# A change to a kernel

A Trainium2 kernel in raw Bass for eight cores. Each change is traced through the code before it is run; then its result is given, and at the end why.

## The inputs

From the reference program:

~~~python
D_MODEL = 2048
BATCH = 8
SEQ = 2048
DEPTH = 1
D_ATT = D_MODEL // 2
ATT_HEAD_DIM = 128
N_ATT_HEADS = D_ATT // ATT_HEAD_DIM
Q_BLOCK = 128
D_SSD = D_MODEL
SSD_HEAD_DIM = 64
N_SSD_HEADS = D_SSD // SSD_HEAD_DIM
SSD_GROUPS = 8
D_STATE = 128
CONV_K = 4
CHUNK = 128
D_XBC = D_SSD + 2 * SSD_GROUPS * D_STATE
D_MIX = D_ATT + D_SSD
PROJ_SIZES = (D_ATT, D_ATT, D_ATT, N_ATT_HEADS, D_ATT, D_SSD, D_XBC, N_SSD_HEADS)
D_PROJ = sum(PROJ_SIZES)
NORM_EPS = 1e-5
kernel_name = "fox_ssd_parallel_heads_deepnorm"
def setup_inputs(seed: int = 0) -> dict:
    key = jax.random.key(seed)
    ks = jax.random.split(key, 12)
    beta = (8.0 * DEPTH) ** -0.25
    x = jax.random.normal(ks[0], (BATCH, SEQ, D_MODEL), jnp.float32)
    w_in = jax.random.normal(ks[1], (DEPTH, D_MODEL, D_PROJ), jnp.float32) * D_MODEL ** -0.5
    b_forget = 2.0 + 0.5 * jax.random.normal(ks[2], (DEPTH, N_ATT_HEADS), jnp.float32)
    conv_w = jax.random.normal(ks[3], (DEPTH, CONV_K, D_XBC), jnp.float32) * CONV_K ** -0.5
    conv_b = 0.02 * jax.random.normal(ks[4], (DEPTH, D_XBC), jnp.float32)
    dt0 = jnp.exp(jax.random.uniform(ks[5], (DEPTH, N_SSD_HEADS), jnp.float32,
                                     math.log(1e-3), math.log(1e-1)))
    dt_bias = dt0 + jnp.log(-jnp.expm1(-dt0))
    a_log = jnp.log(jax.random.uniform(ks[6], (DEPTH, N_SSD_HEADS), jnp.float32, 1.0, 16.0))
    d_skip = 1.0 + 0.1 * jax.random.normal(ks[7], (DEPTH, N_SSD_HEADS), jnp.float32)
    ssd_norm_w = 1.0 + 0.1 * jax.random.normal(ks[8], (DEPTH, D_SSD), jnp.float32)
    w_out = jax.random.normal(ks[9], (DEPTH, D_MIX, D_MODEL), jnp.float32) * (D_MIX ** -0.5) * beta
    ln_g = 1.0 + 0.1 * jax.random.normal(ks[10], (DEPTH, D_MODEL), jnp.float32)
    ln_b = 0.02 * jax.random.normal(ks[11], (DEPTH, D_MODEL), jnp.float32)
    return {"x": x, "w_in": w_in, "b_forget": b_forget, "conv_w": conv_w, "conv_b": conv_b,
            "dt_bias": dt_bias, "a_log": a_log, "d_skip": d_skip, "ssd_norm_w": ssd_norm_w,
            "w_out": w_out, "ln_g": ln_g, "ln_b": ln_b}
~~~

## The kernel

This version passes the check below. Parts that the changes do not touch are left out, as marked.

~~~python
import math
import numpy as np
import ml_dtypes
import concourse.bass as bass
import concourse.mybir as mybir
from concourse.bass_utils import run_bass_kernel_spmd
F32 = mybir.dt.float32
BF16 = mybir.dt.bfloat16
I32 = mybir.dt.int32
AF = mybir.ActivationFunctionType
ALU = mybir.AluOpType
L = 2048
D = 2048
# ... lines 14 to 20 left out
class Buf:
    __slots__ = ("name", "w", "r", "excl")
    def __init__(self, name, excl=False):
        self.name = name
        self.w = None
        self.r = {}
        self.excl = excl
class Prog:
# ... lines 29 to 36 left out
    def _sem(self, key):
        if key not in self.cnt:
            self.cnt[key] = 0
            self.sem_order.append(key)
# ... lines 41 to 75 left out
    def op(self, eng, fn, reads=(), writes=(), signal=True):
# ... lines 77 to 89 left out
        self.ops[eng].append((waits, fn, (eng, 1) if signal else None))
        return tok
    def dma(self, eng, pairs, key, reads=(), writes=(), **kw):
# ... lines 93 to 95 left out
        for i, (o, a) in enumerate(pairs):
            def fn(e, o=o, a=a):
                return e.dma_start(out=o, in_=a, **kw)
            self.ops[eng].append((waits if i == 0 else {}, fn, (key, 16)))
# ... lines 100 to 105 left out
    def wait_all(self, eng, toks):
# ... lines 107 to 112 left out
        self.ops[eng].append((waits, None, None))
# ... lines 114 to 117 left out
    def emit(self):
        nc = self.nc
        from contextlib import ExitStack
# ... lines 121 to 141 left out
def inherit(news, olds):
    for n in news:
        for o in olds:
            for k, v in list(o.r.items()) + ([o.w] if o.w else []):
                if n.r.get(k, 0) < v:
                    n.r[k] = v
class Mem:
# ... lines 149 to 157 left out
    def alloc(self, shape, dtype, name="t"):
        esz = 2 if dtype == BF16 else 4
        nbytes = int(np.prod(shape[1:])) * esz
        off = (self.cur + 31) // 32 * 32
        self.offs[name] = off
        assert off + nbytes <= self.top, "SBUF overflow %s need %d at %d top %d" % (name, nbytes, off, self.top)
        self.cur = off + nbytes
        self.peak = max(self.peak, self.cur)
        self.n += 1
        return self.nc.alloc_sbuf_tensor_at("%s_%s%d" % (name, self.tag, self.n), list(shape), dtype, offset=off)
# ... lines 168 to 172 left out
def slab_plan():
# ... lines 174 to 180 left out
    plan.append(("fd", fd))
    for hp in range(4):
        plan.append(("vz%d" % hp, list(range(V0 + hp * 256, V0 + (hp + 1) * 256))
                     + list(range(ZA0 + hp * 256, ZA0 + (hp + 1) * 256))))
        for h in (2 * hp, 2 * hp + 1):
            plan.append(("qk%d" % h, list(range(Q0 + h * 128, Q0 + (h + 1) * 128))
                         + list(range(K0 + h * 128, K0 + (h + 1) * 128))))
    for g in range(8):
        plan.append(("z%d" % g, list(range(ZS0 + g * 256, ZS0 + (g + 1) * 256))))
        plan.append(("xs%d" % g, list(range(XBC0 + g * 256, XBC0 + (g + 1) * 256))))
        plan.append(("bc%d" % g, list(range(XBC0 + 2048 + g * 128, XBC0 + 2048 + (g + 1) * 128))
                     + list(range(XBC0 + 3072 + g * 128, XBC0 + 3072 + (g + 1) * 128))))
    offs = {}
    o = 0
    for name, cols in plan:
        offs[name] = (o, len(cols))
        o += 16 * len(cols)
# ... lines 198 to 204 stand in the diff
    for n, w in CP_FIELDS:
        offs[n] = (o, w)
        o += w
    return offs, o
def make_wpack(w_in):
    plan, offs, tot = slab_plan()
    wp = np.zeros((128, tot), np.float32)
    for name, cols in plan:
        o, W = offs[name]
        blk = np.zeros((D, W), np.float32)
        idx = np.array(cols)
        ok = idx >= 0
        blk[:, ok] = w_in[:, idx[ok]]
        wp[:, o:o + 16 * W] = blk.reshape(16, 128, W).transpose(1, 0, 2).reshape(128, 16 * W)
    return wp
def make_cpack(b_forget, conv_w, conv_b, dt_bias, a_log, d_skip, ssd_norm_w, ln_g, ln_b):
    offs, tot = cp_layout()
    cp = np.zeros((128, tot), np.float32)
    def put(name, arr):
        o, w = offs[name]
        cp[:, o:o + w] = arr
    put("ident", np.eye(128, dtype=np.float32))
    s = np.arange(128)[:, None]
    l = np.arange(128)[None, :]
    maskT = np.where(l >= s, 0.0, NEG).astype(np.float32)
    put("mask4", np.tile(maskT, (1, 4)))
    put("ones", np.ones((128, 512), np.float32))
    s127 = np.zeros((128, 128), np.float32)
    s127[127] = 1.0
    put("sel127", s127)
    selA = np.zeros((128, 8, 128), np.float32)
# ... lines 236 to 238 left out
    put("selAneg", selA.reshape(128, -1))
    pr = np.zeros((128, 3), np.float32)
# ... lines 241 to 246 left out
    put("prm3", pr)
    put("dskip", np.tile(d_skip[None, :], (128, 1)))
    put("normw", np.tile(ssd_norm_w[None, :], (128, 1)))
    put("lng", np.tile(ln_g[None, :], (128, 1)))
    put("lnb", np.tile(ln_b[None, :], (128, 1)))
    cbg = np.zeros((128, 512), np.float32)
# ... lines 253 to 264 stand in the diff
                           3072 + np.arange(g * 128, (g + 1) * 128)])
def make_convdg(conv_w):
    dgs = np.zeros((8, 128, 3, 4, 128), np.float32)
    r = np.arange(128)
    for g in range(8):
        wg = conv_w[:, group_channels(g)].reshape(4, 4, 128)
        for j in range(3):
            for k in range(4):
                dgs[g, r, j, k, r] = wg[k, j]
    return dgs.reshape(8, 128, 1536)
def build_program(dbg=False, phases=3):
# ... lines 276 to 278 left out
    x_tok = nc.dram_tensor("x_tok", [L, D], F32, kind="ExternalInput").ap()
    xT = nc.dram_tensor("xT", [D, L], F32, kind="ExternalInput").ap()
    wpack = nc.dram_tensor("wpack", [128, wtot], F32, kind="ExternalInput").ap()
    w_out = nc.dram_tensor("w_out", [3072, D], F32, kind="ExternalInput").ap()
    cpack = nc.dram_tensor("cpack", [128, ctot], F32, kind="ExternalInput").ap()
    out = nc.dram_tensor("out", [L, D], F32, kind="ExternalOutput").ap()
# ... lines 285 to 289 left out
    wob = nc.dram_tensor("wob", [128, 24, D], BF16, kind="Internal").ap()
# ... lines 291 to 299 left out
    mem = Mem(nc, nc.sbuf_base, nc.sbuf_top)
# ... lines 301 to 307 left out
    def MM(outap, lhsT, rhs, start, stop, reads, writes, signal=None):
        if signal is None:
            signal = stop
        return p.op("pe", lambda e: e.matmul(outap, lhsT, rhs, start=start, stop=stop), reads, writes, signal)
    def TR(outap, in_, ident, reads, writes, signal=True):
        return p.op("pe", lambda e: e.transpose(outap, in_, ident), reads, writes, signal)
    def ACT(outap, in_, func, reads, writes, bias=None, scale=1.0, accum=None):
        def fn(e):
            kw = {}
            if bias is not None:
                kw["bias"] = bias
            if accum is not None:
                kw["accum_out"] = accum
            return e.activation(out=outap, in_=in_, func=func, scale=scale, **kw)
        return p.op("act", fn, reads, writes)
    def TT(eng, outap, in0, in1, op, reads, writes):
        return p.op(eng, lambda e: e.tensor_tensor(out=outap, in0=in0, in1=in1, op=op), reads, writes)
    def TS(eng, outap, in0, s1, s2, op0, op1, reads, writes):
        def fn(e):
            if s2 is None:
                return e.tensor_scalar(out=outap, in0=in0, scalar1=s1, scalar2=None, op0=op0)
            return e.tensor_scalar(out=outap, in0=in0, scalar1=s1, scalar2=s2, op0=op0, op1=op1)
        return p.op(eng, fn, reads, writes)
    def STT(eng, outap, in0, scalar, in1, op0, op1, reads, writes):
        return p.op(eng, lambda e: e.scalar_tensor_tensor(out=outap, in0=in0, scalar=scalar, in1=in1,
                                                          op0=op0, op1=op1), reads, writes)
    def CPY(eng, outap, in_, reads, writes):
        if eng == "act":
            return p.op("act", lambda e: e.copy(out=outap, in_=in_), reads, writes)
        return p.op(eng, lambda e: e.tensor_copy(out=outap, in_=in_), reads, writes)
    b_xT = [[Buf("xT%d_%d" % (q, i)) for i in range(16)] for q in range(4)]
    xT_bf = mem.alloc([128, 4, 16, 512], BF16, "xT_bf")
    w_bf = nc.alloc_sbuf_tensor_at("w_out_bf", [128, 16, D], BF16, offset=(mem.base + 31) // 32 * 32)
    b_w = [Buf("w%d" % i) for i in range(24)]
    def xtile(kc, t):
        return xT_bf[:, t // 4, kc, (t % 4) * 128:(t % 4 + 1) * 128]
    w_v = w_out.rearrange("(kb p) n -> p kb n", p=128)
    ident_bf = mem.alloc([128, 128], BF16, "ident_bf")
    mask4_bf = mem.alloc([128, 512], BF16, "mask4")
    ident_f = mem.alloc([128, 128], F32, "ident_f")
    ones_f = mem.alloc([128, 128], F32, "ones_f")
# ... lines 349 to 355 stand in the diff
    offs_of = mem.offs
    b_prm = Buf("prm")
    slabs = [mem.alloc([128, 16, 256], BF16, "slab%d" % i) for i in range(2)]
    b_slab = [Buf("slab%d" % i) for i in range(2)]
    nb_tok = mem.alloc([128, 16, 32], F32, "nb_tok")
    dt_tok = mem.alloc([128, 16, 32], F32, "dt_tok")
    ea_tok = mem.alloc([128, 16, 32], F32, "ea_tok")
    cd_bc = mem.alloc([128, 32, 16], F32, "cd_bc")
    totc = mem.alloc([128, 16], F32, "totc")
    dtde = mem.alloc([128, 16, 32], F32, "dtde")
    b_ssdc = Buf("ssdc")
# ... lines 367 to 369 left out
    def SILU2(outap, psum_ap, reads, writes, in_view=None, tt_view=None):
# ... lines 371 to 375 left out
        STT("dve", outap, tv, 1.0, pv, ALU.add, ALU.mult, [b_tt[k]] + list(reads), writes)
    p.dma("pool", [(ident_bf[:, :], cp("ident"))], "constbf", writes=[b_const])
    p.dma("sp", [(ident_f[:, :], cp("ident")), (ones_f[:, :], cp("ones", 0, 128)), (prm[:, 0:3], cp("prm3")),
                 ], "constf", writes=[b_const, b_prm])
    b_dsk = Buf("dskip")
    p.dma("sp", [(dskip[:, :], cp("dskip"))], "dskip", writes=[b_dsk])
    TS("dve", dskip[:, :], dskip[:, :], 0.5, None, ALU.mult, None, [], [b_dsk])
# ... lines 383 to 394 left out
    qT = [mem.alloc([128, L], BF16, "qT0")]
# ... lines 396 to 398 left out
    b_q = [Buf("q%d" % i) for i in range(3)]; b_k = [Buf("k%d" % i) for i in range(3)]
    b_gz = [Buf("gz%d" % i) for i in range(2)]; b_vp = [Buf("vp%d" % i) for i in range(2)]
# ... lines 401 to 425 left out
    def vz_evac(bk, hp, t):
        vs, k = hp % 2, t % 2
        CPY("act", vp[vs][:, t, :, 0:128], banks[bk][:, 0:256].rearrange("p (a b) -> p a b", a=2),
            [bkb[bk]], [b_vp[vs]])
        ACT(ttb[k][:, 0:256], banks[bk][:, 256:512], AF.Tanh, [bkb[bk]], [b_tt[k]], scale=0.5)
        STT("dve", gz[vs][:, t, :], ttb[k][:, 0:256], 1.0, banks[bk][:, 256:512], ALU.add, ALU.mult,
            [b_tt[k], bkb[bk]], [b_gz[vs]])
# ... lines 433 to 435 left out
    def qk_evac(bk, h, j, g4):
        hs = h % 3
        if j == 0:
            ACT(qT[hs][:, g4 * 512:(g4 + 1) * 512], banks[bk][:, :], AF.Copy, [bkb[bk]], [b_q[hs]], scale=SCALE)
        else:
            CPY("dve", kT[hs][:, g4 * 512:(g4 + 1) * 512], banks[bk][:, :], [bkb[bk]], [b_k[hs]])
# ... lines 442 to 476 left out
    SP = mem.alloc([128, L], F32, "SP")
# ... lines 478 to 480 left out
    s127 = mem.alloc([128, 128], F32, "s127")
# ... lines 482 to 488 left out
    b_F = Buf("Fst"); b_Gtok = Buf("Gtok"); b_s127 = Buf("s127"); b_dG = Buf("dG"); b_cbg = Buf("cbg")
# ... lines 490 to 547 left out
    def start_fd(q):
# ... lines 549 to 552 left out
        ACT(SP[:, q * 512:(q + 1) * 512], banks[bk][:, :], AF.Exp, [bkb[bk], b_prm], [b_SP],
            bias=prm[:, 3:4], scale=prm[:, 1:2])
# ... lines 555 to 605 left out
    def gen_dt():
        bk = nextP()
        for c in range(16):
            TR(banks[bk][:, c * 32:(c + 1) * 32], dt0[0:32, c * 128:(c + 1) * 128], ident_f[0:32, 0:32],
               [b_dt0, b_const], [bkb[bk]], signal=(c == 15))
        CPY("dve", fl(dt_tok), banks[bk][:, :], [bkb[bk]], [b_dtt])
        yield
        TS("dve", dt0[0:32, :], dt0[0:32, :], prm[0:32, 4:5], None, ALU.mult, None, [b_prm], [b_dt0])
        yield
        for c in range(16):
            p.op("dve", lambda e, c=c: e.tensor_tensor_scan(
                out=dt0[0:32, c * 128:(c + 1) * 128], data0=ones_f[0:32, 0:1].to_broadcast([32, 128]),
                data1=dt0[0:32, c * 128:(c + 1) * 128], initial=0.0, op0=ALU.mult, op1=ALU.add),
                 [b_const], [b_dt0])
            if c % 4 == 3:
                yield
# ... lines 622 to 626 left out
        p.dma("sp", [(fl(cd_bc), tot_d.rearrange("h c -> (h c)").unsqueeze(0).to_broadcast([128, 512]))], "tot",
              reads=[b_totd], writes=[b_tot])
        yield
        bk = nextP()
        for c in range(16):
            TR(banks[bk][:, c * 32:(c + 1) * 32], dt0[0:32, c * 128:(c + 1) * 128], ident_f[0:32, 0:32],
               [b_dt0, b_const], [bkb[bk]], signal=(c == 15))
        CPY("dve", fl(ea_tok), banks[bk][:, :], [bkb[bk]], [b_at])
        yield
        TT("dve", dtde[:, :, :], cd_bc[:, :, :].rearrange("p h c -> p c h"), ea_tok[:, :, :], ALU.subtract,
           [b_tot, b_at], [b_ssdc])
        ACT(fl(cd_bc), fl(cd_bc), AF.Exp, [b_ssdc], [b_tot])
        yield
        ACT(fl(dtde), fl(dtde), AF.Exp, [b_ssdc], [b_ssdc])
        TS("dve", fl(dt_tok), fl(dt_tok), 0.5, None, ALU.mult, None, [], [b_dtt])
        TT("dve", fl(dtde), fl(dtde), fl(dt_tok), ALU.mult, [b_dtt], [b_ssdc])
        yield
        TS("dve", fl(nb_tok), fl(dt_tok), 1e-18, None, ALU.max, None, [b_dtt], [b_dta])
        ACT(fl(nb_tok), fl(nb_tok), AF.Ln, [b_dta], [b_dta])
        yield
        TT("dve", fl(nb_tok), fl(nb_tok), fl(ea_tok), ALU.subtract, [b_dta, b_at, b_tot], [b_ssdc])
        ACT(fl(ea_tok), fl(ea_tok), AF.Exp, [b_at, b_ssdc], [b_ssdc])
        TS("dve", fl(ea_tok), fl(ea_tok), 0.5, None, ALU.mult, None, [], [b_ssdc])
        inherit([b_q[2], b_k[2]], [b_dt0])
        yield
# ... lines 652 to 654 left out
    if phases >= 1:
        gz.append(mem.alloc([128, 16, 256], F32, "gz1"))
        vp.append(mem.alloc([128, 16, 2, 130], BF16, "vp1"))
# ... lines 658 to 662 left out
        dq = [nc.alloc_sbuf_tensor_at("dq0", [128, 512], F32, offset=offs_of["dt_tok"]),
              mem.alloc([128, 512], F32, "dq1"),
              nc.alloc_sbuf_tensor_at("dq2", [128, 512], F32, offset=offs_of["ident_f"])]
        dqo = [nc.alloc_sbuf_tensor_at("dqo%d" % i, [128, 512], BF16, offset=offs_of["tt%d" % i] + 1024)
               for i in range(2)]
        b_dqo = [Buf("dqo%d" % i) for i in range(4)]
        b_dq = [Buf("dq%d" % i) for i in range(3)]
        b_P = [Buf("P%d" % i) for i in range(3)]; b_acc = [Buf("acc%d" % i) for i in range(2)]
        b_rv = [Buf("rv%d" % i) for i in range(2)]; b_atg = [Buf("atg%d" % i) for i in range(2)]
        b_att = [Buf("att%d" % i) for i in range(2)]
        inherit(b_dq[1:2] + b_gz[1:] + b_vp[1:] + b_P + b_acc + b_rv + b_atg + b_att, start_bufs)
        p.op("dve", lambda e: e.memset(vp[1][:, :, :, 128:130], 2.0), [], [b_vp[1]])
        att_offs = dict(offs_of)
        in_att = [False]
        offs_of.update(att_offs)
        o = offs_of
        RA = Mem(nc, o["Fst"], o["qT0"])
        RA2 = Mem(nc, o["qT0"], o["gz0"])
        RB = Mem(nc, o["gz0"], o["vz_slab"])
# ... lines 682 to 684 left out
        RD2 = Mem(nc, o["gz1"], mem.top)
        for r_ in (RA, RA2, RB, RC, RD1, RE, RD2):
            r_.offs = offs_of
            r_.tag = "r"
        for i in (2, 3):
            slabs.append(RC.alloc([128, 16, 256], BF16, "slab%d" % i))
            b_slab.append(Buf("slab%d" % i))
        uT = RB.alloc([128, 4, 515], BF16, "uT")
# ... lines 693 to 698 stand in the diff
        B_tok = [RB.alloc([128, 4, 128], BF16, "B_tok%d" % i) for i in range(2)]
        xs_tok = [RB.alloc([128, 4, 256], BF16, "xs_tok%d" % i) for i in range(2)]
        gz_tok = [RB.alloc([128, 4, 256], BF16, "gz_tok%d" % i) for i in range(2)]
        dec_bf = [RE.alloc([128, 512], BF16, "dec%d" % i) for i in range(4)]
        dq.append(RE.alloc([128, 512], F32, "dq3"))
        dqo += [RE.alloc([128, 512], BF16, "dqo%d" % i) for i in (2, 3)]
        b_dq.append(Buf("dq3"))
# ... lines 706 to 710 left out
        st6 = [RA.alloc([128, 4, 6], F32, "st6%d" % i) for i in range(2)]
        mv = [RA.alloc([128, 2], F32, "mv%d" % i) for i in range(2)]
        sc2 = [RA.alloc([128, 2], F32, "sc2%d" % i) for i in range(2)]
        nmr = RA.alloc([128, 2], F32, "nmr")
        yn_bf = [RD1.alloc([128, 256], BF16, "yn%d" % i) for i in range(2)]
        ysm = [RD1.alloc([128, 2, 128], BF16, "ysm%d" % i) for i in range(2)]
# ... lines 717 to 723 stand in the diff
        xd = [RA2.alloc([128, 256], F32, "xd%d" % i) for i in range(2)]
        t1 = [RA.alloc([128, 256], F32, "t1%d" % i) for i in range(2)]
        t2 = [RA.alloc([128, 256], F32, "t2%d" % i) for i in range(2)]
        carry = RA.alloc([128, 256], F32, "carry")
        prev_bf = RA.alloc([128, 256], BF16, "prev_bf")
        b_nmr = Buf("nmr")
        def bufs(n, k):
            return [Buf("%s%d" % (n, i)) for i in range(k)]
        b_uT = bufs("uT", 4); b_dg = bufs("dg", 2); b_cbst = bufs("cbst", 2)
        b_BT = bufs("BT", 2); b_CT = bufs("CT", 2); b_Btok = bufs("Btok", 2)
        b_xs = bufs("xs", 2); b_gzt = bufs("gzt", 2)
        b_normw = bufs("normw", 2); b_cb = bufs("cb", 2); b_dec = bufs("dec", 4)
        b_MT = bufs("MT", 2); b_Xdd = bufs("Xdd", 2); b_xd = bufs("xd", 2); b_t1 = bufs("t1", 2)
        b_t2 = bufs("t2", 2); b_uf = bufs("uf", 6); b_carry = Buf("carry"); b_prev = Buf("prev")
# ... lines 738 to 750 left out
        def load_small(g):
            if g < 8:
                p.dma("sp", [(cbst[g % 2][0:2, :], cbs_d[:, g, :])], "cbst%d" % (g % 2), reads=[b_cbsd],
                      writes=[b_cbst[g % 2]])
# ... lines 755 to 761 left out
        def load_dec(i):
            if i < 128:
                p.dma("sp", [(dec_bf[i % 4][:, :], dec_d[i])], "dec%d" % (i % 4), reads=[b_decd[i]],
                      writes=[b_dec[i % 4]])
        def dq_of(i):
            return i % 3 if i % 3 < 2 or i < DQ_TURN else 3
        def dec_load(i):
            if i < 128:
                k = dq_of(i)
                p.dma("sp", [(dq[k][:, :], acs_d[i // 16, i % 16].rearrange("h l -> (h l)")
                              .unsqueeze(0).to_broadcast([128, 512]))], "dq%d" % k, reads=[b_acsd], writes=[b_dq[k]])
        def dec_add(i):
            if i < 128:
                k, g, c = dq_of(i), i // 16, i % 16
                v = dq[k][:, :].rearrange("p (a b) -> p a b", a=4)
                TT("pool", dq[k][:, :], dq[k][:, :], mask4_bf[:, :], ALU.add, [b_const], [b_dq[k]])
                TT("dve", v, v, nb_tok[:, c, 4 * g:4 * g + 4].unsqueeze(2).to_broadcast([128, 4, 128]), ALU.add,
                   [b_ssdc], [b_dq[k]])
        def dec_out(i):
            return i % 2 + (2 if i >= DQ_LAST else 0)
        def dec_exp(i):
            k, o_ = dq_of(i), dec_out(i)
            ACT(dqo[o_][:, :], dq[k][:, :], AF.Exp, [b_dq[k]], [b_dqo[o_]])
        def dec_store(i):
            o_ = dec_out(i)
            p.dma("sp", [(dec_d[i], dqo[o_][:, :])], "dqs%d" % o_, reads=[b_dqo[o_]], writes=[b_decd[i]])
        def bc4(ap2d):
            return ap2d.unsqueeze(2).to_broadcast([128, 4, 64])
        def v4(ap2d):
            return ap2d.rearrange("p (a b) -> p a b", a=4)
# ... lines 792 to 800 left out
        def later(k, fn):
            if in_att[0]:
                fn()
            else:
                defq.append([k + 1, fn])
        def tick(flush=False):
            ready = []
            for it in list(defq):
                it[0] -= 1
                if flush or it[0] <= 0:
                    defq.remove(it)
                    ready.append(it[1])
# ... lines 813 to 816 left out
        def SILU_L(outap, psum_ap, reads, writes, in_view=None, tt_view=None):
            k = tti[0] % 2
            tti[0] += 1
            ACT(ttb[k][:, :], psum_ap, AF.Tanh, reads, [b_tt[k]], scale=0.5)
            tv = ttb[k][:, :] if tt_view is None else tt_view(ttb[k][:, :])
            pv = psum_ap if in_view is None else in_view(psum_ap)
            later(1, lambda: STT("dve", outap, tv, 1.0, pv, ALU.add, ALU.mult, [b_tt[k]] + list(reads), writes))
        def gen_A(Q):
            g, q = Q // 4, Q % 4
            s, par = g % 2, Q % 2
            if q == 0:
                p.op("dve", lambda e: e.memset(uT[:, :, 0:3], 0.0), [], b_uT)
            else:
                CPY("dve", uT[:, :, 0:3], uT[:, :, 512:515], [], b_uT)
            if q == 0 and g > 0:
                pending.append(lambda: load_seq(3 * g + 3))
            sbc, sxs, sz = 3 * g, 3 * g + 1, 3 * g + 2
            def proj(j):
                k, j0 = ((sxs, 0), (sxs, 128), (sbc, 0), (sbc, 128))[j]
                slab, bs = slabs[k % 4], b_slab[k % 4]
                bk = openb[0] = nextA()
                for kc in range(16):
                    MM(banks[bk][:, :], slab[:, kc, j0:j0 + 128], xT_bf[:, q, kc, :],
                       kc == 0, kc == 15, [bs, b_xT[q][kc]], [bkb[bk]])
                    if kc % 4 == 3 and kc < 15:
                        yield 0.88
                openb[0] = None
                CPY("act", uT[:, j, 3:515], banks[bk][:, :], [bkb[bk]], [b_uT[j]])
                yield 0.88
            def conv_fm(j):
                dst, bd = (BT[par], b_BT[par]) if j == 2 else (CT[par], b_CT[par])
                bk = nextA()
                for k in range(4):
                    MM(banks[bk][:, :], dg[s][:, j * 4 + k, :], uT[:, j, k:k + 512],
                       k == 0, False, [b_dg[s], b_uT[j]], [bkb[bk]], signal=False)
                MM(banks[bk][:, :], cbst[s][:, j * 128:(j + 1) * 128], ones_bf[:, :], False, True,
# ... lines 853 to 868 stand in the diff
                   cbst[s][:, j * 128:(j + 1) * 128].unsqueeze(1).to_broadcast([128, 4, 128]), True, False,
                   [b_const2, b_cbst[s]], [bkb[bk]], signal=False)
                for cc in range(4):
                    for k in range(4):
                        MM(banks[bk][:, cc * 128:(cc + 1) * 128], uT[:, j, cc * 128 + k:cc * 128 + k + 128],
                           dg[s][:, j * 4 + k, :], False, cc == 3 and k == 3, [b_dg[s], b_uT[j]], [bkb[bk]],
                           signal=(cc == 3 and k == 3))
                r4 = lambda a: a.rearrange("p (a b) -> p a b", a=4)
                SILU_L(xs_tok[par][:, :, j * 128:(j + 1) * 128], banks[bk][:, :], [bkb[bk]], [b_xs[par]],
                      in_view=r4, tt_view=r4)
                yield 1.4
            def tr_B():
                p.dma("sp", [(B_tok[par][:, :, :], BT[par][:, :])], "btr%d" % par, reads=[b_BT[par]],
                      writes=[b_Btok[par]], transpose=True)
            def z_unit(c2):
                slab, bs = slabs[sz % 4], b_slab[sz % 4]
                bk = openb[0] = nextA()
                for cc in range(2):
                    t = 4 * q + 2 * c2 + cc
                    for kc in range(16):
# ... lines 889 to 891 left out
                        if kc % 8 == 7 and not (cc == 1 and kc == 15):
                            yield 0.89
                openb[0] = None
                SILU_L(gz_tok[par][:, 2 * c2:2 * c2 + 2, :].rearrange("p a b -> p (a b)"), banks[bk][:, :],
                      [bkb[bk]], [b_gzt[par]])
                yield 0.89
# ... lines 898 to 912 stand in the diff
            if Q == 31:
                inherit([b_mb[1]], [b_slab[2]])
                load_mb(1)
            yield from conv_tok(0)
            later(2, tr_B)
            zg = z_unit(0)
            yield from zg
            yield from conv_tok(1)
            if Q == 31:
                inherit([b_lng], b_uT + b_dg[0:1] + [b_cv])
                p.dma("sp", [(lng[:, :], cp("lng"))], "lng", writes=[b_lng])
            yield -1
            yield from z_unit(1)
            if g == 7:
                if q < 3:
                    pending.append(lambda: load_w(4 * q, 4 * q + 4))
                else:
                    load_w(12, 16)
                    inherit([b_xt[1]], [b_slab[3]])
# ... lines 932 to 935 left out
        def front(n):
            g, c, par, cq, i2 = idx(n)
            ck = slice(cq * 128, (cq + 1) * 128)
            MM(banks[0][:, 0:128], BT[par][:, ck], CT[par][:, ck], True, True, [b_BT[par], b_CT[par]], [bkb[0]])
            ACT(cb_bf[i2][:, :], banks[0][:, 0:128], AF.Copy, [bkb[0]], [b_cb[i2]], scale=0.25)
        def front_mid(n):
            g, c, par, cq, i2 = idx(n)
            hs4 = slice(4 * g, 4 * g + 4)
            TT("dve", MT_bf[i2][:, :].rearrange("p (a b) -> p a b", a=4),
               dec_bf[n % 4][:, :].rearrange("p (a b) -> p a b", a=4),
               cb_bf[i2][:, :].unsqueeze(1).to_broadcast([128, 4, 128]), ALU.mult,
               [b_dec[n % 4], b_cb[i2]], [b_MT[i2]])
            TT("pool", v4(Xdd[i2][:, :]), v4(xs_tok[par][:, cq, :]), bc4(dtde[:, c, hs4]), ALU.mult,
               [b_xs[par], b_ssdc], [b_Xdd[i2]])
            TT("pool", v4(xd[i2][:, :]), v4(xs_tok[par][:, cq, :]), bc4(dskip[:, hs4]), ALU.mult,
               [b_xs[par], b_dsk], [b_xd[i2]])
        def back_pe(n):
            g, c, par, cq, i2 = idx(n)
            yb = 1 + 3 * i2
            ck = slice(cq * 128, (cq + 1) * 128)
            for hl in range(4):
                MM(banks[yb][:, hl * 64:(hl + 1) * 64], MT_bf[i2][:, hl * 128:(hl + 1) * 128],
                   xs_tok[par][:, cq, hl * 64:(hl + 1) * 64], hl == 0, hl == 3 and c == 0,
                   [b_MT[i2], b_xs[par]], [bkb[yb]], signal=(hl == 3 and c == 0))
            if c < 15:
                MM(banks[5][:, 0:256], B_tok[par][:, cq, :], Xdd[i2][:, :], True, True,
                   [b_Btok[par], b_Xdd[i2]], [bkb[5]])
            if c > 0:
                MM(banks[yb][:, 256:512], CT[par][:, ck], prev_bf[:, :], False, True,
                   [b_CT[par], b_prev], [bkb[yb]])
        def back_ew(n):
# ... lines 967 to 974 stand in the diff
                STT("dve", carry[:, :], banks[5][:, 0:256], 0.5, carry[:, :], ALU.mult, ALU.add,
# ... lines 976 to 981 stand in the diff
                TT("dve", t2[i2][:, :], t1[i2][:, :], banks[yb][:, 0:256], ALU.add,
                   [b_t1[i2], bkb[yb]], [b_t2[i2]])
                TT("pool", t2[i2][:, :], t2[i2][:, :], xd[i2][:, :], ALU.add, [b_xd[i2]], [b_t2[i2]])
            else:
                TT("dve", t2[i2][:, :], xd[i2][:, :], banks[yb][:, 0:256], ALU.add,
                   [b_xd[i2], bkb[yb]], [b_t2[i2]])
            TT("pool", uf[n % 6][:, :], t2[i2][:, :], gz_tok[par][:, cq, :], ALU.mult, [b_t2[i2], b_gzt[par]],
               [b_uf[n % 6]])
        def post_sq(n):
            i2, i8 = n % 2, n % 8
            ACT(junk[:, :], uf[n % 6][:, :], AF.Square, [b_uf[n % 6]], [b_junk, b_ss[i8]], scale=1.0 / 16.0,
                accum=ss[:, i8:i8 + 1])
        def post_rs(n0, k):
# ... lines 995 to 997 left out
            TS("dve", x, x, 4.0 * EPS, None, ALU.add, None, [], bs)
            TS("dve", y.bitcast(I32), x.bitcast(I32), 1, None, ALU.logical_shift_right, None, bs, br)
            TS("dve", y.bitcast(I32), y.bitcast(I32), -1.0, 1597463007.0, ALU.mult, ALU.add, [], br)
            for _ in range(3):
                STT("dve", w, y, -0.5, y, ALU.mult, ALU.mult, br, [b_nrw])
                STT("dve", w, w, 1.0, x, ALU.mult, ALU.mult, bs, [b_nrw])
                STT("dve", y, w, 1.5, y, ALU.add, ALU.mult, [b_nrw], br)
        def post_yn(n):
            g, c, par, cq, i2 = idx(n)
            i8 = n % 8
            i3 = n % 3
            STT("dve", yn_bf[i3][:, :], uf[n % 6][:, :], rstd[:, i8:i8 + 1], normw[g % 2][:, :], ALU.mult, ALU.mult,
# ... lines 1010 to 1014 left out
        def post_st(n):
            g, c, par, cq, i2 = idx(n)
            i3 = n % 3
            bm = Buf("mix")
            mix_toks.append(p.dma("sp", [(mixs[c, :, 8 + 2 * g:10 + 2 * g, :], ysm[i3][:, :, :])],
                                  "ysm%d" % i3, reads=[b_ysm[i3]], writes=[bm]))
            b_mix[c].append(bm)
# ... lines 1022 to 1029 left out
        def run_A(upto, need_mark=False):
            while state["gen"] is not None and (state["spent"] < upto or (need_mark and not state["mark"])):
                v = next(state["gen"], None)
                tick(v is None or v < 0)
                if v is None:
                    state["gen"] = None
                    state["mark"] = True
                elif v < 0:
                    state["mark"] = True
                elif v == 0:
# ... lines 1040 to 1046 stand in the diff
            off = offs_of[like]
            return nc.alloc_sbuf_tensor_at(name, shape, dtype, offset=off)
        early_b = b_uT + b_dg[0:1] + b_cbst[0:1] + [b_cv] + b_BT + b_CT + b_Btok + b_xs + b_gzt
        mb = [at("slab0", [128, 24, 128], BF16, "mb0"), at("slab2", [128, 24, 128], BF16, "mb1")]
        xt = [at("slab1", [128, D], F32, "xt0"), at("slab3", [128, D], F32, "xt1")]
        b_mb = bufs("mb", 3); b_xt = bufs("xt", 3)
        inherit([b_mb[0]], [b_slab[0]]); inherit([b_mb[1]], [b_slab[2]])
        lng = at("uT", [128, D], F32, "lng")
        b_lng = Buf("lng"); b_lnb = Buf("lnb"); b_st = bufs("st", 2); b_mv = bufs("mv", 2); b_sc2 = bufs("sc2", 2)
# ... lines 1056 to 1062 stand in the diff
            if t < 16:
                p.dma("sp", [(mb[t % 3][:, :, :].rearrange("p k t -> p (k t)"), mixs[t].rearrange("p k t -> p (k t)"))],
                      "mb%d" % (t % 3), reads=b_mix[t], writes=[b_mb[t % 3]])
        def load_x(t):
            if t < 16:
                p.dma("sp", [(xt[t % 3][:, :], x_tok[t * 128:(t + 1) * 128, :])], "xt%d" % (t % 3),
# ... lines 1069 to 1071 left out
        def stats(t, n):
            rr = xt[t % 3][:, n * 512:(n + 1) * 512]
            p.op("dve", lambda e: e.bn_stats(out=st6[t % 2][:, n, :], in_=rr), [b_xt[t % 3]], [b_st[t % 2]])
        def finish(t):
# ... lines 1076 to 1080 left out
            r = xt[ms]
            p.op("dve", lambda e: e.bn_aggr(out=mv[sc][:, :], in_=st6[sc][:, :, :].rearrange("p a b -> p (a b)")),
                 [b_st[sc]], [b_mv[sc]])
            TS("dve", sc2[sc][:, 0:1], mv[sc][:, 1:2], EPS, None, ALU.add, None, [b_mv[sc]], [b_sc2[sc]])
# ... lines 1085 to 1088 left out
            inherit(b_pc, [b_xt[ms]])
            for i in ((3, 0, 1, 2) if t == 15 else (0, 1, 2, 3)):
                cs = slice(i * 512, (i + 1) * 512)
                pass
                if i < 3 or t < 15:
                    STT("dve", r[:, cs], r[:, cs], mv[sc][:, 0:1], lng[:, cs], ALU.subtract, ALU.mult,
                        [b_mv[sc], b_lng, b_xt[ms]], [b_pc[i]])
                    STT("dve", r[:, cs], r[:, cs], sc2[sc][:, 0:1], late["lnb"][:, cs], ALU.mult, ALU.add,
                        [b_sc2[sc], b_lnb], [b_pc[i]])
                else:
                    TS("dve", nmr[:, 0:1], mv[sc][:, 0:1], sc2[sc][:, 0:1], -1.0, ALU.mult, ALU.mult,
                       [b_mv[sc], b_sc2[sc]], [b_nmr])
                    ACT(r[:, cs], r[:, cs], AF.Identity, [b_nmr, b_sc2[sc], b_xt[ms]], [b_pc[i]],
                        bias=nmr[:, 0:1], scale=sc2[sc][:, 0:1])
                    TT("pool", r[:, cs], r[:, cs], lng[:, cs], ALU.mult, [b_lng], [b_pc[i]])
                    TT("pool", r[:, cs], r[:, cs], late["lnb"][:, cs], ALU.add, [b_lnb], [b_pc[i]])
                out_toks.append(p.dma("sp", [(out[t * 128:(t + 1) * 128, cs], r[:, cs])], "rr%d%d" % (ms, i),
                                      reads=[b_pc[i]]))
            inherit([b_xt[ms]], b_pc)
        def gen_out():
            for t in range(16):
# ... lines 1110 to 1115 left out
                def evac(n):
                    rr = xt[ms][:, n * 512:(n + 1) * 512]
                    STT("dve", rr, rr, ALPHA, banks[bk4[n]][:, :], ALU.mult, ALU.add, [bkb[bk4[n]]], [b_xt[ms]])
                    if t > 0:
                        stats(t, n)
                if t == 0:
                    order = list(range(12)) + list(range(16, 24))
                    for n in range(4):
                        for i, kb in enumerate(order):
                            mm(n, kb, i == 0, False)
                            if i % 5 == 4:
                                yield 1.1
                    for n in range(4):
# ... lines 1129 to 1131 left out
                        yield 0.9
                else:
                    for n in range(4):
                        for kb in range(24):
                            mm(n, kb, kb == 0, kb == 23)
                            if kb % 6 == 5 and kb < 23:
                                yield 1.3
# ... lines 1139 to 1141 left out
                        yield 1.3
                if t == 0:
                    while "lnb" not in late:
                        yield 0.0
                    p.dma("sp", [(late["lnb"][:, :], cp("lnb"))], "lnb", writes=[b_lnb])
# ... lines 1147 to 1151 left out
        def S_mm(i):
# ... lines 1153 to 1156 left out
            c0 = j * 128 if j > 0 else 0
# ... lines 1158 to 1167 left out
        def E_act(i):
# ... lines 1169 to 1171 left out
            c0 = j * 128 if j > 0 else 0
            ps = i % 3
            bias = G_tok[:, kb, h:h + 1] if j >= 0 else G_off[:, g - 1, kb, h:h + 1]
            ACT(Pb[ps][:, c0:512], banks[sb][:, c0:512], AF.Exp, [bkb[sb], b_Gtok], [b_P[ps]], bias=bias)
        def PV_mm(i):
# ... lines 1177 to 1181 left out
            ob = 4 if j < 0 else 6
# ... lines 1183 to 1192 left out
        def O_fin(h, g):
            s = g % 2
            vs, hl = (h // 2) % 2, h % 2
            for hf in range(2):
                dst = acc[s][:, 2 * hf:2 * hf + 2, 0:129]
                src = banks[6 + hf][:, :].rearrange("p (a b) -> p a b", a=2)[:, :, 0:129]
                if g > 0:
                    TT("dve", dst, src, dst, ALU.add, [bkb[6 + hf], b_acc[s]], [b_acc[s]])
                else:
                    CPY("dve", dst, src, [bkb[6 + hf]], [b_acc[s]])
            p.op("dve", lambda e: e.reciprocal(out=rv[s][:, :], in_=acc[s][:, :, 128]), [b_acc[s]], [b_rv[s]])
            for qb in range(4):
                STT("dve", atg[s][:, qb, :], acc[s][:, qb, 0:128], rv[s][:, qb:qb + 1],
                    gz[vs][:, 4 * g + qb, hl * 128:(hl + 1) * 128], ALU.mult, ALU.mult,
                    [b_acc[s], b_rv[s], b_gz[vs]], [b_atg[s]])
        def O_tr(h, g):
            s = g % 2
            a3 = (4 * h + g) % 2
            p.dma("sp", [(attst[a3][:, :].rearrange("p (a b) -> p a b", a=4),
                          atg[s][:, :, :].rearrange("p a b -> p (a b)"))], "attr%d" % a3, reads=[b_atg[s]],
                  writes=[b_att[a3]], transpose=True)
            stq.append((h, g))
            if len(stq) > 1:
                O_st(*stq.pop(0))
        def O_st(h, g):
            a3 = (4 * h + g) % 2
            bm = Buf("mix")
            mix_toks.append(p.dma("sp", [(mixs[4 * g:4 * g + 4, :, h, :].rearrange("t p w -> p t w"),
                                          attst[a3][:, :].rearrange("p (t w) -> p t w", t=4))], "att%d" % a3,
                                  reads=[b_att[a3]], writes=[bm]))
            for t in range(4 * g, 4 * g + 4):
                b_mix[t].append(bm)
# ... lines 1225 to 1233 left out
        def dec_step(i):
            if i < DQ_START:
                return
            if i == DQ_START:
                inherit(b_dq[0:1], [b_dtt, b_dta, b_ssdc])
                inherit(b_dq[2:3], [b_const, b_G, b_at, b_dt0, b_dtt])
# ... lines 1240 to 1251 left out
        for i, (h, g, kb) in enumerate(steps):
            i_pair = i % 80
            if i_pair == 0:
# ... lines 1255 to 1257 left out
                if hp == 3:
                    inherit(early_b, [b_gz[0], b_vp[0]])
                    inherit(b_slab[2:4], b_vz4)
                    inherit(b_dec + b_dq[3:4] + b_dqo[2:4], [b_q[2], b_k[2]])
                    inherit(b_tt, b_dqo[0:2])
                    load_seq(0)
                    load_dg(0)
                    p.dma("sp", [(cwb[:, :], cp("convbc"))], "cwb", writes=[b_cwb])
                    p.op("dve", lambda e: e.memset(cbst[0][:, :], 0.0), [], [b_cbst[0]])
                    p.dma("sp", [(cbst[0][0:2, :], cbs_d[:, 0, :])], "cbst0", reads=[b_cbsd], writes=[b_cbst[0]])
# ... lines 1268 to 1273 left out
            if i == 256:
                assert ndq[0] >= DQ_TURN
                inherit([b_const2], b_dq[2:3])
# ... lines 1277 to 1281 left out
                next(dtgen, None)
            dec_step(i)
            if i_pair == 79 and gen is not None:
                for _ in gen:
                    pass
            if i + 1 < len(steps):
                S_mm(i + 1)
# ... lines 1289 to 1295 stand in the diff
                front(1)
                front_mid(1)
            if gen is not None:
                while done < (i_pair + 1) * 128 // 80:
                    done += 1
                    next(gen, None)
            PV_mm(i)
            if kb == 4 * g - 1:
                O_off(h, g)
            if kb == 4 * g + 3:
                O_fin(h, g)
                trq.append((i + 3, h, g))
# ... lines 1308 to 1314 left out
            dec_exp(m)
            dec_store(m)
            dec_load(m + 3)
            dec_add(m + 1)
        start_gen(1)
        run_A(3.5)
# ... lines 1321 to 1327 stand in the diff
        p.op("dve", lambda e: e.memset(cbst[1][:, :], 0.0), [], [b_cbst[1]])
        A_COST = 25.7
        LAG = 5
        LEAD = 7.0
        for n in range(128 + LAG + 2):
            Q, cq = n // 4, n % 4
            if cq == 0 and n <= 124:
                run_to(Q + 1, 0.0)
# ... lines 1336 to 1348 left out
            def fill(part):
                upto = base + A_COST * part
                if n < 124 and upto > A_COST:
                    run_to(Q + 2, upto - A_COST)
# ... lines 1353 to 1386 left out
def kernel(x, w_in, b_forget, conv_w, conv_b, dt_bias, a_log, d_skip, ssd_norm_w, w_out, ln_g, ln_b):
    x = np.asarray(x, np.float32)
    wpack = make_wpack(np.asarray(w_in, np.float32)[0])
    cpack = make_cpack(np.asarray(b_forget, np.float32)[0], np.asarray(conv_w, np.float32)[0],
                       np.asarray(conv_b, np.float32)[0], np.asarray(dt_bias, np.float32)[0],
                       np.asarray(a_log, np.float32)[0], np.asarray(d_skip, np.float32)[0],
                       np.asarray(ssd_norm_w, np.float32)[0], np.asarray(ln_g, np.float32)[0],
                       np.asarray(ln_b, np.float32)[0])
    wo = np.ascontiguousarray(np.asarray(w_out, np.float32)[0])
    cdg = make_convdg(np.asarray(conv_w, np.float32)[0])
    nc, _, _ = build_program()
    in_maps = []
    for b in range(NCORES):
        in_maps.append({"x_tok": np.ascontiguousarray(x[b]), "xT": np.ascontiguousarray(x[b].T),
                        "wpack": wpack, "w_out": wo, "cpack": cpack, "convdg": cdg})
    res = run_bass_kernel_spmd(nc, in_maps, core_ids=list(range(NCORES)))
    return np.stack([np.asarray(r["out"], np.float32) for r in res.results], axis=0)
~~~

## The check

Each version is built for the chip and then run in the instruction-level simulator with its race detector on. The run must end, and the outputs must be finite and agree with the reference within bounds. A version can fail by a data race, a semaphore race, a deadlock, NaN or inf, wrong values, a read of memory that it has not written, or a refusal by the build. The simulator fills memory that was never written with NaN and refuses most reads of bytes that still belong to an earlier tile.

## Change 1, to the kernel above

~~~diff
--- before.py
+++ after.py
@@ -198,7 +198,7 @@
     return plan, offs, o
 CP_FIELDS = [("ident", 128), ("mask4", 512), ("ones", 512), ("selAneg", 1024),
              ("sel127", 128), ("prm3", 3), ("dskip", 32), ("normw", 2048), ("lng", 2048),
-             ("lnb", 2048), ("convbg", 512), ("convbc", 40)]
+             ("lnb", 2048), ("convbg", 512), ("convbc", 80)]
 def cp_layout():
     offs = {}
     o = 0
@@ -253,12 +253,13 @@
     for g in range(8):
         cbg[g] = conv_b[group_channels(g)]
     put("convbg", cbg)
-    cbc = np.zeros((128, 8, 5), np.float32)
-    for g in range(8):
-        ch = 3072 + g * 128 + np.arange(128)
-        cbc[:, g, 0:4] = conv_w[:, ch].T
-        cbc[:, g, 4] = conv_b[ch]
-    put("convbc", cbc.reshape(128, 40))
+    cbc = np.zeros((128, 2, 8, 5), np.float32)
+    for b in range(2):
+        for g in range(8):
+            ch = 3072 - 1024 * b + g * 128 + np.arange(128)
+            cbc[:, b, g, 0:4] = conv_w[:, ch].T
+            cbc[:, b, g, 4] = conv_b[ch]
+    put("convbc", cbc.reshape(128, 80))
     return cp
 def group_channels(g):
     return np.concatenate([np.arange(g * 256, (g + 1) * 256), 2048 + np.arange(g * 128, (g + 1) * 128),
@@ -349,7 +350,7 @@
     ones_bf = mem.alloc([128, 512], BF16, "ones_bf")
     prm = mem.alloc([128, 8], F32, "prm")
     dskip = mem.alloc([128, 32], F32, "dskip")
-    cwb = mem.alloc([128, 40], F32, "cwb")
+    cwb = mem.alloc([128, 80], F32, "cwb")
     b_cwb = Buf("cwb")
     b_const = Buf("const")
     b_const2 = Buf("const2")
@@ -693,6 +694,8 @@
         dg = [RB.alloc([128, 12, 128], BF16, "dg0"), RD1.alloc([128, 12, 128], BF16, "dg1")]
         cv = RB.alloc([128, 512], F32, "cv")
         b_cv = Buf("cv")
+        cv2 = RA2.alloc([128, 512], F32, "cv2")
+        b_cv2 = Buf("cv2")
         cbst = [RB.alloc([128, 512], BF16, "cbst0"), RD1.alloc([128, 512], BF16, "cbst1")]
         BT = [RB.alloc([128, 512], BF16, "BT%d" % i) for i in range(2)]
         CT = [RB.alloc([128, 512], BF16, "CT%d" % i) for i in range(2)]
@@ -717,7 +720,8 @@
         yn_bf.append(RD1.alloc([128, 256], BF16, "yn2"))
         ysm.append(RD1.alloc([128, 2, 128], BF16, "ysm2"))
         w_ex = RD2.alloc([128, 8, D], BF16, "w_ex")
-        uf = [RD2.alloc([128, 256], F32, "uf%d" % i) for i in range(6)]
+        uf = [RD2.alloc([128, 256], F32, "uf%d" % i) for i in range(5)]
+        uf.append(nc.alloc_sbuf_tensor_at("uf5", [128, 256], F32, offset=offs_of["dq3"]))
         cb_bf = [RA2.alloc([128, 128], BF16, "cb_bf%d" % i) for i in range(2)]
         MT_bf = [RA2.alloc([128, 512], BF16, "MT%d" % i) for i in range(2)]
         Xdd = [RA2.alloc([128, 256], BF16, "Xdd%d" % i) for i in range(2)]
@@ -853,16 +857,16 @@
                    [b_cbst[s], b_const], [bkb[bk]])
                 SILU_L(dst[:, :], banks[bk][:, :], [bkb[bk]], [bd])
                 yield 1.1
-            def conv_C():
-                c0 = g * 5
-                ACT(cv[:, :], uT[:, 3, 0:512], AF.Identity, [b_uT[3], b_cwb], [b_cv], bias=cwb[:, c0 + 4:c0 + 5],
+            def conv_ew(j, buf, bb, outap, ob):
+                c0 = (8 * (3 - j) + g) * 5
+                ACT(buf[:, :], uT[:, j, 0:512], AF.Identity, [b_uT[j], b_cwb], [bb], bias=cwb[:, c0 + 4:c0 + 5],
                     scale=cwb[:, c0:c0 + 1])
                 def taps():
                     for k in range(1, 4):
-                        STT("dve", cv[:, :], uT[:, 3, k:k + 512], cwb[:, c0 + k:c0 + k + 1], cv[:, :], ALU.mult,
-                            ALU.add, [b_uT[3], b_cwb], [b_cv])
+                        STT("dve", buf[:, :], uT[:, j, k:k + 512], cwb[:, c0 + k:c0 + k + 1], buf[:, :], ALU.mult,
+                            ALU.add, [b_uT[j], b_cwb], [bb])
                 later(1, taps)
-                later(3, lambda: SILU_L(CT[par][:, :], cv[:, :], [b_cv], [b_CT[par]]))
+                later(3, lambda: SILU_L(outap, buf[:, :], [bb], ob))
             def conv_tok(j):
                 bk = nextA()
                 MM(banks[bk][:, :].rearrange("p (a b) -> p a b", a=4), ones_bf[:, 0:128],
@@ -898,15 +902,19 @@
             yield from proj(3)
             for i_, v in enumerate(proj(2)):
                 if i_ == 0:
-                    conv_C()
+                    conv_ew(3, cv, b_cv, CT[par][:, :], [b_CT[par]])
                 yield v
             if q == 3:
                 pending.append(lambda: load_seq(3 * g + 4))
             if Q == 31:
                 inherit([b_xt[0]], [b_slab[1]])
                 load_x(0)
-            yield from proj(0)
-            yield from conv_fm(2)
+            for i_, v in enumerate(proj(0)):
+                if i_ == 0 and Q > 0:
+                    conv_ew(2, cv2, b_cv2, BT[par][:, :], [b_BT[par]])
+                yield v
+            if Q == 0:
+                yield from conv_fm(2)
             yield from proj(1)
             if q == 3:
                 pending.append(lambda: load_seq(3 * g + 5))
@@ -967,8 +975,6 @@
             g, c, par, cq, i2 = idx(n)
             yb = 1 + 3 * i2
             hs4 = slice(4 * g, 4 * g + 4)
-            if 0 < c < 15:
-                TT("dve", v4(carry[:, :]), v4(carry[:, :]), bc4(cd_bc[:, hs4, c]), ALU.mult, [b_ssdc], [b_carry])
             if c == 0:
                 TS("dve", carry[:, :], banks[5][:, 0:256], 0.5, None, ALU.mult, None, [bkb[5]], [b_carry])
             elif c < 15:
@@ -976,6 +982,8 @@
                     [bkb[5]], [b_carry])
             if c < 15:
                 CPY("act", prev_bf[:, :], carry[:, :], [b_carry], [b_prev])
+            if c < 14:
+                TT("pool", v4(carry[:, :]), v4(carry[:, :]), bc4(cd_bc[:, hs4, c + 1]), ALU.mult, [b_ssdc], [b_carry])
             if c > 0:
                 TT("dve", v4(t1[i2][:, :]), v4(banks[yb][:, 256:512]), bc4(ea_tok[:, c, hs4]), ALU.mult,
                    [bkb[yb], b_ssdc], [b_t1[i2]])
@@ -1040,7 +1048,7 @@
                     return
                 else:
                     state["spent"] += v
-        ssd_bufs = (b_cbst + b_BT + b_CT + b_Btok + b_xs + b_gzt + b_cb + b_dec
+        ssd_bufs = ([b_cv2] + b_cbst + b_BT + b_CT + b_Btok + b_xs + b_gzt + b_cb + b_dec
                     + b_MT + b_Xdd + b_xd + b_t1 + b_t2 + [b_carry, b_prev])
         out_toks = []
         def at(like, shape, dtype, name):
@@ -1056,7 +1064,7 @@
         late = {}
         def alloc_late():
             late["lnb"] = at("xs_tok0", [128, D], F32, "lnb")
-            xt.append(at("cb_bf0", [128, D], F32, "xt2"))
+            xt.append(at("qT0", [128, D], F32, "xt2"))
             mb.append(at("BT0", [128, 24, 128], BF16, "mb2"))
             inherit([b_lnb, b_xt[2], b_mb[2]], ssd_bufs)
         def load_mb(t):
@@ -1289,7 +1297,7 @@
             if hp == 3 and i_pair >= 12:
                 run_A(A_COST * (i_pair - 11) / 64)
             if hp == 3 and i_pair == 76:
-                inherit(b_cb + b_MT + b_Xdd + b_xd, [b_q[0], b_k[0]])
+                inherit([b_cv2] + b_cb + b_MT + b_Xdd + b_xd, [b_q[0], b_k[0]])
                 run_A(1e9)
                 front(0)
                 front_mid(0)
@@ -1321,7 +1329,7 @@
         for _, h2, g2 in trq:
             O_tr(h2, g2)
         O_st(*stq.pop(0))
-        att_bufs = (b_dq[1:2] + [b_F, b_Gtok, b_const] + b_q + b_k + b_gz + b_vp + b_P + b_acc + b_rv + b_atg + b_att)
+        att_bufs = (b_dq[1:4] + b_dqo + [b_F, b_Gtok, b_const] + b_q + b_k + b_gz + b_vp + b_P + b_acc + b_rv + b_atg + b_att)
         inherit(b_dg[1:] + b_cbst[1:] + b_normw[1:] + b_yn + b_ysm + b_w[16:24] + b_uf + b_t1 + b_t2 + [b_carry, b_prev] + b_normw[0:1] + [b_junk, b_nrw, b_nmr] + b_ss + b_rstd + b_st + b_mv
                 + b_sc2, att_bufs)
         p.dma("sp", [(normw[0][:, :], cp("normw", 0, 256))], "normw0", writes=[b_normw[0]])
~~~

### Trace

1. Hunks in order.
 - `convbc` grows from 40 to 80 columns; `cbc` gains an axis b for C (0) and B (1).
 - `cwb` grows to [128, 80] F32, 320 bytes instead of 160.
 - `cv2`, 2048 bytes, becomes the first visible `RA2` allocation, with `b_cv2`.
 - `uf5` leaves `RD2` for the offset of `dq3` in `RE`.
 - `conv_C` becomes `conv_ew(j, buf, bb, outap, ob)`.
 - For Q > 0 the B convolution moves from `conv_fm(2)` on the PE to ScalarE and VectorE, started inside `proj(0)`.
 - The carry decay moves from the start of chunk c on VectorE to the end of chunk c-1 on Pool.
 - `ssd_bufs`, the inherit at `i_pair == 76` and `att_bufs` gain buffers; `xt2` is placed at `qT0`.

2. Constants. For b=0 the channels are 3072+128g, for b=1 they are 2048+128g. `c0 = (8 * (3 - j) + g) * 5`: j=3, g=0 gives 0; j=2, g=0 gives 40, which is b=1; j=2, g=7 gives 75, and column 79 is the last. `group_channels` also puts 2048+128g in slot j=2. The tap k weight meets `uT[:, j, k:k + 512]` in both paths, and the bias is column 4. `convbc` is the last field, so no other offset moves. The load `cwb[:, :], cp("convbc")` is 80 wide on both sides.

3. Value of B. `conv_fm` ended in `SILU_L` over a bank holding conv plus bias. `conv_ew` ends in `SILU_L(outap, buf[:, :], ...)` over the same sum in F32. Both give (tanh(x/2)+1)·x, so the 0.25 in `front` stays right. The operands are SBUF F32 and bf16 with [128,1] F32 scalars, the form C already takes, and both engines may read them.

4. Does deferred work issue before its readers? In post-attention mode `later(k)` stores k+1 and each yield ticks once. `proj(3)` covers yields 1-4, `proj(2)` 5-8, `proj(0)` 9-12, `proj(1)` 13-16, `conv_tok(0)` 17.
 - C: created at 5, taps at tick 6, tanh at 8, final STT at 10.
 - B: created at 9, after `proj(2)` issued its copy into `uT[:, 2]`; taps at 10, tanh at 12, STT into `BT` at 14.
 - `tr_B` is queued after yield 17 with count 3 and runs at 20, after the write at 14. The `b_BT` write and read then give the semaphore wait.

5. Can `ttb` be overwritten before its deferred STT is issued? Up to the mark tick, the tanh events fall at 8, 12, before tick 17, before 21 and before 22; their STTs at 10, 14, 18, 22 and the mark tick. Only the last two of these overlap, and they take alternate k.

6. Can `BT[par]` for Q+2 be written in program order while Q still has chunks to read? `LEAD = 7.0` appears to bound the early run of Q+2. Yield 8 brings the spent cost to 7.04; `BT` is written at tick 14, later than C's write at tick 10. `run_to` and the line that sets `base` are left out, but the new B write is no earlier than the existing C write. Q > 0 now costs 24.0 rather than 25.1, while the lead passed on is `upto - A_COST`, not a function of that sum. No hazard is visible.

7. Reuse of `cv2` in the next Q: the ScalarE write declares `[b_cv2]` as written, and both the tanh and the STT of the previous Q declare it as read. Each tap names it in `writes`, so each follows the last writer. At Q=31 `lng` overwrites `uT`; the B taps were issued at tick 10, long before that inherit, which names all of `b_uT`.

8. Bytes in `RA2`: cv2 2048, cb 2×256, MT 2×1024, Xdd 2×512, xd 2×1024, total 7680. The first 4096 bytes are `qT0`. The old 5632 bytes already passed that edge with `[b_q[0], b_k[0]]` as owners, which agrees with `kT0` following up to 8192. Head 6 uses slot 0 in steps 0-39 of the last pair and head 7 uses slot 1, so all slot 0 readers are issued by step 76. `b_cv2` is in that inherit, and its first write is in Q=1, after `start_gen(1)`. Lines 396-398 are left out, so the adjacency is inferred.

9. `xt2` needs 8192 bytes. `cb_bf0` now sits at +2048, so `at("qT0", ...)` keeps the region start and covers `cv2` too; `b_cv2` is in `ssd_bufs`, which `alloc_late` inherits. `offs_of` still holds the key `qT0`.

10. Space. `cwb` shifts later allocations by 160, a multiple of 32, so transpose alignment survives. `RD2` held at least w_ex 32768 + 6×1024 = 38912 before. Now it needs 37888 and has 160 less room: closed. The attention tiles over the same range, as far as their shapes can be inferred, are gz1 16384, vp1 8320, dq1 2048, P 3072, acc about 4160, rv about 64, atg 2048, attst 2048: 38144. That leaves 768 or more, against 160.

11. `uf5` is 1024 bytes inside the 2048 of `dq3`, whose offset is recorded by the earlier `RE.alloc`. Who last touches `dq3`? A `dec_exp`, issued before `start_gen(1)`. The inherit that covers `b_uf` comes later and now takes `b_dq[1:4] + b_dqo`. With `b_dq[3]`, the first write at n=5 waits for the last exp. The late tiles lie at `xs_tok0`, `BT0` and `qT0`, apart from `RE` as far as printed.

12. Carry by hand. c=0: carry = 0.5·S0, `prev_bf` copies it, Pool multiplies by cd[1]. c=1: the STT adds 0.5·S1, prev copies, Pool multiplies by cd[2]. c=7: adds S7, copies, multiplies by cd[8]. c=13 multiplies by cd[14]; c=14 adds and copies without a multiply; c=15 touches nothing. The old sequence gives the same products. Index c+1 reaches at most 14 of 16.

13. Carry order. The Pool multiply writes `b_carry`, so it waits for the ScalarE copy that reads it; the next VectorE STT writes `b_carry` and waits for Pool. Is `cd_bc` ready for Pool, since its Exp is marked `b_tot`? The `nb_tok` subtract reads `b_tot` and writes `b_ssdc`, and later `b_ssdc` writers chain from it, so the wait on `b_ssdc` carries the order. Operands are all SBUF, as Pool needs.

14. PSUM. Dropping `conv_fm(2)` changes the phase of `nextA`, whose body is left out. Accesses are tracked by `bkb`, and the deferred STTs of `conv_tok` and `z_unit` keep their distance to the following `nextA` calls. The removed PE reads of `dg` and `cbst` slot 2 leave no consumer, and Q=0 still uses them.

15. Weighing. No fault is found. The riskiest new access is the `uf5` write over `dq3`, closed by `b_dq[1:4] + b_dqo` in `att_bufs`; next is `cv2` over `qT0`, closed by the inherit at step 76. What remains uncertain is the hidden allocation lines and the hidden `nextA` and `run_to`. The forecast is a pass.

Verdict before the run: it passes the check (chance of passing: 87 in 100).

### Result

The version passed the check. It also gave the right result on a Trainium2 chip.

## Why change 1 passed

A near version failed with a data race:

~~~text
RaceCondition: Single-core race (core 0)
READ(lng_177) without proper synchronization with prior op WRITE(xt2_179) that updates s127 to 16, but this READ only waited on s127 >= 0. The prior op is SDMA packets on HWDGE queue of SP (qSPDynamicHW) engines 0,1,2,3,4,5,6,7,8,9,10,11,12,13,14,15 (#792 on engine 0).
Prior Instruction I-23856 :  SP DMACopy out=[dt.float32@xt2_179_set:[[2048, 128], [1, 2048]]] in=[dt.float32@x_tok_set+524288:[[2048, 128], [1, 2048]]] queue=qSPDynamicHW mode=Copy oob_is_err=True cce_op=AluOpType.bypass single_packet=False ant_dge_precooked=True  update:S[s127]+=16
[cut]
~~~

From that version to this one:

~~~diff
--- before.py
+++ after.py
@@ -1049,5 +1049,5 @@
                 else:
                     state["spent"] += v
-        ssd_bufs = (b_cbst + b_BT + b_CT + b_Btok + b_xs + b_gzt + b_cb + b_dec
+        ssd_bufs = ([b_cv2] + b_cbst + b_BT + b_CT + b_Btok + b_xs + b_gzt + b_cb + b_dec
                     + b_MT + b_Xdd + b_xd + b_t1 + b_t2 + [b_carry, b_prev])
         out_toks = []
@@ -1065,5 +1065,5 @@
         def alloc_late():
             late["lnb"] = at("xs_tok0", [128, D], F32, "lnb")
-            xt.append(at("cb_bf0", [128, D], F32, "xt2"))
+            xt.append(at("qT0", [128, D], F32, "xt2"))
             mb.append(at("BT0", [128, 24, 128], BF16, "mb2"))
             inherit([b_lnb, b_xt[2], b_mb[2]], ssd_bufs)
~~~

The easiest break is the placement of `xt2`. It is a [128, 2048] F32 tile, 8192 bytes per partition. `cv2` takes the first 2048 bytes visible in `RA2`, so `cb_bf0` moves from the region start to +2048. A tile placed "like" `cb_bf0` would then end at +10240. `RA2 = Mem(nc, o["qT0"], o["gz0"])` ends at `gz0`, where `RB` begins with `uT`, and `lng = at("uT", ...)` shares that address. With `xt.append(at("qT0", [128, D], F32, "xt2"))` the tile spans 0 to 8192 and, with `kT0` inferred to fill 4096 to 8192, stops short of `lng`.

The near version's run shows the overrun. The message names WRITE(xt2_179) and READ(lng_177), with the read waiting only on `s127 >= 0`. The source offset 524288 is 2·128·2048, so the write is the load for t=2, the first into `xt2`. The two tiles have separate Bufs and `late["lnb"]`-style inherits never tie an `lng` read to `b_xt[2]`. The reader is likely an `lng` use in `finish`. The deciding rule comes from the code: `at` takes only an offset and checks no extent, and waits follow Buf names, not bytes. Before the change `cb_bf0` stood at the region start, so the same line was safe.

The trace in hindsight. The forecast was right. Step 9 decided it: it puts `cb_bf0` at +2048, gives `xt2` 8192 bytes and finds that `qT0` "keeps the region start". It does not say what lies past the end, namely `lng` at `gz0`, and step 15 ranks `uf5` and `cv2` above this placement.

Recounted: 7680 bytes in step 8, costs 24.0 and 25.1 in step 6, 37888 and 38144 bytes in step 10, and the tick numbers of steps 4 and 5 all hold.

Step 6 rests on the hidden `run_to` and `base`, step 8 on the hidden `kT0` placement, step 10 on inferred `acc`, `rv` and `attst` shapes, and step 14 on the hidden `nextA`. The pass settles the build's space and finds no race in this run.

To carry over. When a new tile is allocated at the front of a region, recheck every later tile placed by a neighbour's recorded offset: add its size to the shifted offset and compare the end with the next live tile, because Buf-based waits do not see byte overlap.
